# A change to a kernel

A Trainium2 kernel in Tile. Each change is traced through the code before it is run; then its result is given, and at the end why.

## The reference

~~~python
import jax, jax.numpy as jnp
from jax import lax
import numpy as np
D_MODEL = 1024
BATCH = 1
SEQ = 2048
DEPTH = 2
D_MIX = D_MODEL
GLA_HEADS = 4
GLA_DK = 64
GLA_DV = 128
GLA_WIDTH = GLA_HEADS * GLA_DV
GLA_KEY_WIDTH = GLA_HEADS * GLA_DK
GLA_GATE_RANK = 16
GLA_GATE_TEMP = 16.0
GLA_CHUNK = 64
MLA_HEADS = 4
MLA_NOPE = 128
MLA_ROPE = 64
MLA_QK = MLA_NOPE + MLA_ROPE
MLA_DV = 128
MLA_WIDTH = MLA_HEADS * MLA_DV
MLA_Q_RANK = 256
MLA_KV_RANK = 128
ROPE_THETA = 10000.0
Q_BLOCK = 128
EPS = 1e-6
IN_SPLITS = (GLA_KEY_WIDTH, GLA_KEY_WIDTH, GLA_WIDTH, GLA_GATE_RANK, GLA_WIDTH,
             MLA_Q_RANK, MLA_KV_RANK, MLA_ROPE, MLA_WIDTH)
D_IN = sum(IN_SPLITS)
kernel_name = "hymba_gla_mla_hybrid_trunk"
def rmsnorm(t, g):
    t32 = t.astype(jnp.float32)
    y = t32 * lax.rsqrt(jnp.mean(t32 * t32, axis=-1, keepdims=True) + EPS)
    return (y * g.astype(jnp.float32)).astype(t.dtype)
def apply_rope(t, cos, sin):
    half = t.shape[-1] // 2
    t32 = t.astype(jnp.float32)
    t1, t2 = t32[..., :half], t32[..., half:]
    return jnp.concatenate([t1 * cos - t2 * sin, t1 * sin + t2 * cos], axis=-1).astype(t.dtype)
def gla_mix(q, k, v, log_a, norm_g):
    B, S = q.shape[0], q.shape[1]
    n_chunks = S // GLA_CHUNK
    def to_chunks(t):
        return t.astype(jnp.float32).reshape(B, n_chunks, GLA_CHUNK, GLA_HEADS, -1).transpose(0, 3, 1, 2, 4)
    qc = to_chunks(q) * (GLA_DK ** -0.5)
    kc, vc, lac = to_chunks(k), to_chunks(v), to_chunks(log_a)
    b = jnp.cumsum(lac, axis=3)
    b_last = b[:, :, :, -1:, :]
    q_dec = qc * jnp.exp(b)
    k_inv = kc * jnp.exp(-b)
    k_end = kc * jnp.exp(b_last - b)
    causal = jnp.tril(jnp.ones((GLA_CHUNK, GLA_CHUNK), dtype=bool))
    a_intra = jnp.where(causal, jnp.einsum('bhnik,bhnjk->bhnij', q_dec, k_inv), 0.0)
    o_intra = jnp.einsum('bhnij,bhnjv->bhniv', a_intra, vc)
    chunk_update = jnp.einsum('bhnjk,bhnjv->bhnkv', k_end, vc)
    chunk_decay = jnp.exp(b_last[:, :, :, 0, :])
    def step(state, inp):
        decay, upd = inp
        return decay[..., None] * state + upd, state
    state0 = jnp.zeros((B, GLA_HEADS, GLA_DK, GLA_DV), jnp.float32)
    _, state_prev = lax.scan(step, state0,
                             (jnp.moveaxis(chunk_decay, 2, 0), jnp.moveaxis(chunk_update, 2, 0)))
    state_prev = jnp.moveaxis(state_prev, 0, 2)
    o_inter = jnp.einsum('bhnik,bhnkv->bhniv', q_dec, state_prev)
    o = (o_intra + o_inter).transpose(0, 2, 3, 1, 4).reshape(B, S, GLA_HEADS, GLA_DV)
    o = rmsnorm(o.astype(q.dtype), norm_g)
    return o.reshape(B, S, GLA_WIDTH)
def block_causal_attention(q, k, v):
    B, S = q.shape[0], q.shape[1]
    n_blocks = S // Q_BLOCK
    scale = MLA_QK ** -0.5
    kt = k.transpose(0, 2, 1, 3)
    vt = v.transpose(0, 2, 1, 3)
    qb = q.transpose(0, 2, 1, 3).reshape(B, MLA_HEADS, n_blocks, Q_BLOCK, MLA_QK).transpose(2, 0, 1, 3, 4)
    key_idx = jnp.arange(S)
    def one_block(args):
        q_blk, i = args
        s = jnp.einsum('bhqd,bhkd->bhqk', q_blk, kt).astype(jnp.float32) * scale
        q_idx = i * Q_BLOCK + jnp.arange(Q_BLOCK)
        s = jnp.where(key_idx[None, :] <= q_idx[:, None], s, -jnp.inf)
        p = jax.nn.softmax(s, axis=-1).astype(v.dtype)
        return jnp.einsum('bhqk,bhkd->bhqd', p, vt)
    o = lax.map(one_block, (qb, jnp.arange(n_blocks)))
    return o.transpose(1, 0, 3, 2, 4).reshape(B, S, MLA_HEADS * MLA_DV)
def setup_inputs(seed: int = 0) -> dict:
    key = jax.random.key(seed)
    ks = jax.random.split(key, 16)
    f32 = jnp.float32
    def w(k, shape, fan_in):
        return jax.random.normal(k, shape, f32) * (fan_in ** -0.5)
    def gain(k, shape):
        return 1.0 + 0.02 * jax.random.normal(k, shape, f32)
    x = jax.random.normal(ks[0], (BATCH, SEQ, D_MODEL), f32)
    offsets = jax.random.randint(ks[1], (BATCH, 1), 0, 1024, dtype=jnp.int32)
    positions = offsets + jnp.arange(SEQ, dtype=jnp.int32)[None, :]
    return {
        "x": x,
        "positions": positions,
        "norm_g": gain(ks[2], (DEPTH, D_MODEL)),
        "w_in": w(ks[3], (DEPTH, D_MODEL, D_IN), D_MODEL),
        "w_gla_gate_up": w(ks[4], (DEPTH, GLA_GATE_RANK, GLA_KEY_WIDTH), GLA_GATE_RANK),
        "b_gla_gate": 0.01 * jax.random.normal(ks[5], (DEPTH, GLA_KEY_WIDTH), f32),
        "gla_norm_g": gain(ks[6], (DEPTH, GLA_DV)),
        "mla_q_norm_g": gain(ks[7], (DEPTH, MLA_Q_RANK)),
        "w_uq": w(ks[8], (DEPTH, MLA_Q_RANK, MLA_HEADS * MLA_QK), MLA_Q_RANK),
        "mla_kv_norm_g": gain(ks[9], (DEPTH, MLA_KV_RANK)),
        "w_ukv": w(ks[10], (DEPTH, MLA_KV_RANK, MLA_HEADS * (MLA_NOPE + MLA_DV)), MLA_KV_RANK),
        "q_head_g": gain(ks[11], (DEPTH, MLA_QK)),
        "k_head_g": gain(ks[12], (DEPTH, MLA_QK)),
        "w_out": w(ks[13], (DEPTH, D_MIX, D_MODEL), D_MIX),
    }
def reference(x, positions, norm_g, w_in, w_gla_gate_up, b_gla_gate, gla_norm_g,
              mla_q_norm_g, w_uq, mla_kv_norm_g, w_ukv, q_head_g, k_head_g, w_out):
    B, S = x.shape[0], x.shape[1]
    split_idx = [int(v) for v in np.cumsum(IN_SPLITS)[:-1]]
    inv_freq = ROPE_THETA ** (-jnp.arange(0, MLA_ROPE, 2, dtype=jnp.float32) / MLA_ROPE)
    ang = positions.astype(jnp.float32)[..., None] * inv_freq
    cos = jnp.cos(ang)[:, :, None, :]
    sin = jnp.sin(ang)[:, :, None, :]
    for l in range(DEPTH):
        h = rmsnorm(x, norm_g[l])
        z = h @ w_in[l]
        (g_q, g_k, g_v, g_lr, g_gate,
         c_q, c_kv, k_pe, m_gate) = jnp.split(z, split_idx, axis=-1)
        gate_logit = (g_lr @ w_gla_gate_up[l] + b_gla_gate[l]).astype(jnp.float32)
        log_a = jax.nn.log_sigmoid(gate_logit) / GLA_GATE_TEMP
        o_gla = gla_mix(g_q.reshape(B, S, GLA_HEADS, GLA_DK),
                        g_k.reshape(B, S, GLA_HEADS, GLA_DK),
                        g_v.reshape(B, S, GLA_HEADS, GLA_DV),
                        log_a.reshape(B, S, GLA_HEADS, GLA_DK),
                        gla_norm_g[l])
        o_gla = o_gla * jax.nn.silu(g_gate)
        q = (rmsnorm(c_q, mla_q_norm_g[l]) @ w_uq[l]).reshape(B, S, MLA_HEADS, MLA_QK)
        kv = (rmsnorm(c_kv, mla_kv_norm_g[l]) @ w_ukv[l]).reshape(B, S, MLA_HEADS, MLA_NOPE + MLA_DV)
        k_nope, v = kv[..., :MLA_NOPE], kv[..., MLA_NOPE:]
        k_rope = jnp.broadcast_to(k_pe[:, :, None, :], (B, S, MLA_HEADS, MLA_ROPE))
        k = jnp.concatenate([k_nope, k_rope], axis=-1)
        q = rmsnorm(q, q_head_g[l])
        k = rmsnorm(k, k_head_g[l])
        q = jnp.concatenate([q[..., :MLA_NOPE], apply_rope(q[..., MLA_NOPE:], cos, sin)], axis=-1)
        k = jnp.concatenate([k[..., :MLA_NOPE], apply_rope(k[..., MLA_NOPE:], cos, sin)], axis=-1)
        o_mla = block_causal_attention(q, k, v) * jax.nn.silu(m_gate)
        x = x + jnp.concatenate([o_gla, o_mla], axis=-1) @ w_out[l]
    return x
_drawn_inputs = setup_inputs
def setup_inputs(seed=0):
    import zlib
    import numpy as np
    out = dict(_drawn_inputs(seed))
    spreads = {}
    factors = {'b_gla_gate': 8.0,
     'gla_norm_g': 4.583,
     'mla_q_norm_g': 8.0,
     'mla_kv_norm_g': 8.0,
     'q_head_g': 8.0,
     'k_head_g': 8.0}
    for name, (base, spread) in spreads.items():
        noise = np.random.default_rng([zlib.crc32(name.encode()), seed]).standard_normal(out[name].shape)
        drawn = base * np.exp(spread * noise) if base else spread * noise
        out[name] = __import__('jax').numpy.asarray(drawn.astype(out[name].dtype))
    for name, factor in factors.items():
        out[name] = (out[name] * factor).astype(out[name].dtype)
    return out
~~~

## The kernel

This version passes the check below. Parts that the changes do not touch are left out, as marked.

~~~python
import math
from contextlib import ExitStack
import numpy as np
import concourse.bass as bass
import concourse.tile as tile
from concourse import mybir
from concourse._compat import with_exitstack
F32 = mybir.dt.float32
F32R = mybir.dt.float32r
I32 = mybir.dt.int32
AF = mybir.ActivationFunctionType
ALU = mybir.AluOpType
AX = mybir.AxisListType
PSUM = bass.MemoryType.PSUM
DRAM = bass.MemoryType.DRAM
MARK = lambda nc, l: None
P = 128
S = 2048
D = 1024
NT = S // P
KT = D // P
DEPTH = 2
HEADS = 4
EPS = 1e-6
NUNITS = 12
QG = 256
NG = S // QG
NTP = 3
NQ = 4
NSTG = 3
WLX = (1, 0, 1)
YPX = 1
REST = 2.5
GST = 3
QPOS = [(0, 1), (0, 2), (0, 3)] + [(p, b) for p in range(1, 6) for b in (1, 3)] + [(6, 1), (6, 2), (6, 3)]
PRE = (1, 3, 5, 6)
PACE = [(2.4, 0.203, 1.9, 10.2, 3, 10),
        (2.1, 0.227, 5.8, 4.0, 3, 4)]
PEO = {mybir.EngineType.PE}
BOOT = {mybir.EngineType.PE, mybir.EngineType.Activation, mybir.EngineType.DVE}
C_ID, C_MASK, C_GM, C_TRI, C_IND, C_IF = 0, 128, 256, 384, 512, 514
C_TOT = 546
@with_exitstack
def trunk(ctx: ExitStack, tc: tile.TileContext, x, positions, norm_g, w_in, w_up, b_up, gla_g,
          mq_g, w_uq, mkv_g, w_ukv, q_g, k_g, w_out, consts, out):
    nc = tc.nc
    V, A, T, G = nc.vector, nc.scalar, nc.tensor, nc.gpsimd
    def dma(o, i):
        nc.sync.dma_start(out=o, in_=i)
    cp = ctx.enter_context(tc.tile_pool(name="cp", bufs=1))
    lp = ctx.enter_context(tc.tile_pool(name="lp", bufs=2))
    up = ctx.enter_context(tc.tile_pool(name="up", bufs=NUNITS))
    dp = ctx.enter_context(tc.tile_pool(name="dp", bufs=1, space=DRAM))
    cst = cp.tile([P, C_TOT], F32, name="cst")
    ident = cst[:, C_ID:C_ID + P]
    mask = cst[:, C_MASK:C_MASK + P]
    gmask = cst[:, C_GM:C_GM + P]
    tri_r = cp.tile([P, P], F32R, name="tri_r")
    ind = cst[:, C_IND:C_IND + 2]
    lat = cp.tile([P, 3, S], F32, name="lat")
    kpe = cp.tile([P, NT, 64], F32, name="kpe")
    cos = cp.tile([P, NT, 32], F32, name="cos")
    sin = cp.tile([P, NT, 32], F32, name="sin")
    nsin = cp.tile([P, NT, 32], F32, name="nsin")
    sspe = cp.tile([P, NT], F32, name="sspe")
    rstd = cp.tile([P, DEPTH, NT], F32, name="rstd")
    xd = [dp.tile([P, D], F32, name=f"xd{t}") for t in range(NT)]
    gd = [dp.tile([P, 512], F32, name=f"gd{t}") for t in range(NT)]
    yd = [dp.tile([P, KT, QG], F32, name=f"yd{g}") for g in range(NG)]
    qd = [dp.tile([P, HEADS, 2, 192], F32, name=f"qd{g}") for g in range(NG)]
    def unit(shape, dt, name):
        return up.tile(shape, dt, tag="u", name=name)
    def tr(o, i):
        k = i.shape[0]
        T.transpose(o, i, ident[:k, :k])
    def mm3(o, lh, ll, rh, rl, start, stop):
        T.matmul(o, lhsT=lh, rhs=rh, start=start, stop=False)
        T.matmul(o, lhsT=lh, rhs=rl, start=False, stop=False)
        T.matmul(o, lhsT=ll, rhs=rh, start=False, stop=stop)
    def rsq(pool, v, n, y, tag):
        l = pool.tile([P, n], F32, tag=tag + "l", name="rl")
        A.activation(out=l, in_=v, func=AF.Ln)
        y0 = pool.tile([P, n], F32, tag=tag + "y", name="ry")
        A.activation(out=y0, in_=l, func=AF.Exp, scale=-0.5)
        q = pool.tile([P, n], F32, tag=tag + "q", name="rq")
        V.tensor_tensor(out=q, in0=y0, in1=y0, op=ALU.mult)
        V.tensor_tensor(out=q, in0=q, in1=v, op=ALU.mult)
        V.tensor_scalar(out=q, in0=q, scalar1=-0.5, scalar2=1.5, op0=ALU.mult, op1=ALU.add)
        V.tensor_tensor(out=y, in0=y0, in1=q, op=ALU.mult)
    def addeps(v):
        V.tensor_scalar(out=v, in0=v, scalar1=EPS, scalar2=None, op0=ALU.add)
    def logsig(pool, z, n, tag, bufs=2, a=None):
        if a is None:
            a = pool.tile([P, n], F32, tag=tag, name="ls_a", bufs=bufs)
        A.activation(out=a, in_=z, func=AF.Abs)
        A.activation(out=a, in_=a, func=AF.Exp, scale=-1.0)
        A.activation(out=a, in_=a, func=AF.Ln, bias=1.0)
        V.scalar_tensor_tensor(out=a, in0=z, scalar=0.0, in1=a, op0=ALU.min, op1=ALU.subtract)
        return a
    def silu(pool, z, tag, a=None):
        a = logsig(pool, z, 512, tag, a=a)
        A.activation(out=a, in_=a, func=AF.Exp)
        V.tensor_tensor(out=a, in0=z, in1=a, op=ALU.mult)
        return a
    hd = [dp.tile([P, KT, P], F32, name=f"hd{t}") for t in range(NT)]
    od = [dp.tile([P, 512], F32, name=f"od{t}") for t in range(NT)]
    tc.keep_in_program_order(A.preload_act_table_set("natural_log_exp_and_others"))
    pos_i = sin.rearrange("p t c -> p (t c)")[0:NT, 0:P].bitcast(I32)
    pos_f = cos.rearrange("p t c -> p (t c)")[0:NT, 0:P]
    def rotary(pool, ps):
        tr(ps[:, 0:NT], pos_f)
        pos = pool.tile([P, NT], F32, name="pos", bufs=1)
        V.tensor_copy(pos, ps[:, 0:NT])
        ang = pool.tile([P, NT, 32], F32, tag="osn", name="ang")
        V.tensor_tensor(out=ang, in0=pos.unsqueeze(2).broadcast_to([P, NT, 32]),
                        in1=cst[:, C_IF:C_IF + 32].unsqueeze(1).broadcast_to([P, NT, 32]), op=ALU.mult)
        kk = pool.tile([P, NT, 32], F32, tag="osn", name="kk")
# ... lines 118 to 139 left out
    def rope(eng, pool, o, i, n, c, s, ns, tag, u=None):
        if u is None:
            u = pool.tile([P, n, 64], F32, tag=tag, name="ropeu", bufs=1)
        c2 = c.unsqueeze(2).broadcast_to([P, n, 2, 32])
        eng.tensor_tensor(out=u.rearrange("p n (a b) -> p n a b", a=2),
                          in0=i.rearrange("p n (a b) -> p n a b", a=2), in1=c2, op=ALU.mult)
        w = pool.tile([P, n, 64], F32, tag=tag + "w", name="ropew", bufs=1)
        eng.tensor_tensor(out=w[:, :, 0:32], in0=i[:, :, 32:64], in1=ns, op=ALU.mult)
        eng.tensor_tensor(out=w[:, :, 32:64], in0=i[:, :, 0:32], in1=s, op=ALU.mult)
        eng.tensor_tensor(out=o, in0=u, in1=w, op=ALU.add)
    def layer_g8(l):
        g8 = lp.tile([P, KT], F32, name="g8")
        dma(g8, norm_g[l].rearrange("(k p) -> p k", p=P))
        smalls[l]["g8"] = g8
    def layer_small(l):
        def sdma(o, i):
            (nc.gpsimd if l == 0 else nc.sync).dma_start(out=o, in_=i)
        r = smalls[l]
        r["glag"] = lp.tile([P, 1], F32, name="glag")
        sdma(r["glag"], gla_g[l].rearrange("(k p) -> p k", p=P))
        r["mqg"] = lp.tile([P, 2], F32, name="mqg")
        sdma(r["mqg"], mq_g[l].rearrange("(k p) -> p k", p=P))
        r["mkvg"] = lp.tile([P, 1], F32, name="mkvg")
        sdma(r["mkvg"], mkv_g[l].rearrange("(k p) -> p k", p=P))
        qk2 = lp.tile([P, 2], F32, name="qk2")
        sdma(qk2[:, 0:1], q_g[l, 0:P].rearrange("(k p) -> p k", p=P))
        sdma(qk2[:, 1:2], k_g[l, 0:P].rearrange("(k p) -> p k", p=P))
        r["gqk"] = lp.tile([P, 1], F32, name="gqk")
        r["gqr"] = lp.tile([P, 64], F32, name="gqr")
        sdma(r["gqr"], q_g[l, P:192].partition_broadcast(P))
        r["gkr"] = lp.tile([P, 64], F32, name="gkr")
        sdma(r["gkr"], k_g[l, P:192].partition_broadcast(P))
        w3 = lp.tile([96, 256], F32, name="w3", bufs=1)
# ... lines 173 to 176 left out
        r["w3"] = lp.tile([96, 256], F32R, name="w3r", bufs=1)
        def finish_w3():
            w = r["w3"]
            tc.keep_in_program_order(A.activation(out=w, in_=w3, func=AF.Copy))
            tc.keep_in_program_order(V.tensor_tensor(out=w[64:96, :], in0=w3[64:96, :], in1=w[64:96, :].bitcast(F32),
                                                     op=ALU.subtract))
        r["finish_w3"] = finish_w3
        def finish():
            sc = 192.0 ** -0.5
            tc.keep_in_program_order(V.tensor_tensor(out=r["gqk"], in0=qk2[:, 0:1], in1=qk2[:, 1:2], op=ALU.mult))
            tc.keep_in_program_order(V.tensor_scalar(out=r["gqk"], in0=r["gqk"], scalar1=sc, scalar2=None, op0=ALU.mult))
            tc.keep_in_program_order(V.tensor_scalar(out=r["gqr"], in0=r["gqr"], scalar1=sc, scalar2=None, op0=ALU.mult))
        r["finish"] = finish
    def wchunk(stage, kk, src, cols, n, name, scale, lo=None, us=None, halves=(0, 1)):
        us, pieces = wpieces(stage, kk, src, cols, n, name, scale, lo, us, halves)
        for load, split in pieces:
            load()
            split()
        return us
    def wpieces(stage, kk, src, cols, n, name, scale, lo=None, us=None, halves=(0, 1)):
# ... lines 197 to 199 left out
        def load(half, k0):
            if k0 == 0:
                for part in "hl":
                    us[part, half] = unit([P, 4, n], F32R, f"{name}_{part}{half}")
            st = sts[half, k0] = stage(half, k0)
            r0 = half * 512 + k0 * P
            for c, c_src, w in cols:
                dma(st[:, :, c:c + w], src[r0:r0 + kk * P, c_src:c_src + w].rearrange("(k p) c -> p k c", p=P))
        def split(half, k0):
            st = sts.pop((half, k0))
            hi, ll = us["h", half][:, k0:k0 + kk, :], us["l", half][:, k0:k0 + kk, :]
            if scale[0] == "rows":
                for k in range(kk):
                    g = scale[1][:, half * 4 + k0 + k:half * 4 + k0 + k + 1]
                    if lo is G and k % 2 == 1:
                        G.tensor_scalar(out=st[:, k, :], in0=st[:, k, :], scalar1=g, scalar2=None, op0=ALU.mult)
                        A.activation(out=hi[:, k, :], in_=st[:, k, :], func=AF.Copy)
                        G.tensor_tensor(out=ll[:, k, :], in0=st[:, k, :], in1=hi[:, k, :].bitcast(F32),
                                        op=ALU.subtract)
                        continue
                    A.activation(out=hi[:, k, :], in_=st[:, k, :], func=AF.Copy, scale=g)
                    V.scalar_tensor_tensor(out=ll[:, k, :], in0=st[:, k, :], scalar=g,
                                           in1=hi[:, k, :].bitcast(F32), op0=ALU.mult, op1=ALU.subtract)
            elif half == 0 and lo is V:
                A.activation(out=hi, in_=st, func=AF.Copy, scale=scale[1])
                V.scalar_tensor_tensor(out=ll, in0=st, scalar=scale[1], in1=hi.bitcast(F32),
                                       op0=ALU.mult, op1=ALU.subtract)
            else:
                if half == 0:
                    A.activation(out=st, in_=st, func=AF.Copy, scale=scale[1])
                A.activation(out=hi, in_=st, func=AF.Copy)
                lo.tensor_tensor(out=ll, in0=st, in1=hi.bitcast(F32), op=ALU.subtract)
        keys = [(half, k0) for half in halves for k0 in range(0, 4, kk)]
        return us, [(lambda i=i: load(*i), lambda i=i: split(*i)) for i in keys]
    def split_small(stage, src, n, g, hi, lo):
        sv = stage()[:, 0:n]
        dma(sv, src)
        A.activation(out=hi, in_=sv, func=AF.Copy, scale=g)
        V.scalar_tensor_tensor(out=lo, in0=sv, scalar=g, in1=hi.bitcast(F32), op0=ALU.mult, op1=ALU.subtract)
    def wk(us, k, n):
        return us["h", k // 4][:, k % 4, 0:n], us["l", k // 4][:, k % 4, 0:n]
    smalls = [{} for _ in range(DEPTH)]
    wi, wo = {}, {}
    COLS = {"mi": ([(0, 1552, 448), (448, 1024, 16)], 464), "qk": ([(0, 0, 512)], 512),
            "v": ([(0, 512, 512)], 512), "gt": ([(0, 1040, 512)], 512), "mg": ([(0, 2000, 512)], 512)}
    def pool_stage(pool, kk, tag="stg", bufs=3):
        return lambda n: (lambda half, k0: pool.tile([P, kk, 512], F32, tag=tag, name="stg", bufs=bufs)[:, :, 0:n])
    def wi_pieces(l, which, stage, kk=2, lo=None):
        cols, n = COLS[which]
        wi[which], pieces = wpieces(stage, kk, w_in[l], cols, n, f"w{which}{l}", ("rows", smalls[l]["g8"]),
                                    lo)
        return pieces
    def load_wi(l, which, wp):
        for load, split in wi_pieces(l, which, pool_stage(wp, 2)(COLS[which][1])):
            load()
            split()
    def boot_stage(which):
        got = {}
        def stage(half, k0):
            if half not in got:
                got[half] = unit([P, 4, COLS[which][1]], F32, f"boot{which}{half}")
            return got[half][:, k0:k0 + 2, :]
        return stage
    def block(o, hT, us, n, ins=None):
        for k in range(KT):
            MARK(nc, 'proj')
            wh, wl = wk(us, k, n)
            mm3(o[:, 0:n], hT[:, 0, k, :], hT[:, 1, k, :], wh, wl, k == 0, k == KT - 1)
            for f in (ins or {}).get(k, ()):
                f()
    def open_work(st, l):
        wp = st.enter_context(tc.tile_pool(name=f"wp{l}", bufs=2, reuse_waits="tile"))
        pp = st.enter_context(tc.tile_pool(name=f"pp{l}", bufs=1, space=PSUM, reuse_waits="tile"))
        return wp, pp
    def acc(pp, name):
        return pp.tile([P, 512], F32, tag="acc", name=name, bufs=4)
    def gps(pp, shape, name):
        return pp.tile(shape, F32, tag="g", name=name, bufs=3)
    def x_tile(wp, name):
        return wp.tile([P, D], F32, tag="x", name=name, bufs=3)
    def hT_tile(wp, name):
        return wp.tile([P, 2, KT, P], F32R, tag="hT", name=name)
    def pass1(l, wp, pp, w1):
        sm = smalls[l]
        lr = w1.tile([P, 2, 3, 32], F32R, name="lr", bufs=1)
        Z = w1.tile([P, 2, 256], F32, name="Z", bufs=1)
# ... lines 286 to 289 left out
        def prep_x(t):
            MARK(nc, f'prep{t}')
            xt = x_tile(wp, "xt")
            dma(xt, x[0, t * P:(t + 1) * P, :] if l == 0 else xd[t])
            xs[t] = xt
        def prep_r(t, n=2):
            if l == 0:
                v = w1.tile([P, 2], F32, tag="xv", name="xv")
                for i in range(n):
                    sq = wp.tile([P, D], F32, tag="stg", name="sq", bufs=3)
                    A.activation(out=sq, in_=xs[t + i], func=AF.Square, scale=1.0 / 32.0, accum_out=v[:, i:i + 1])
                addeps(v[:, 0:n])
                rsq(w1, v[:, 0:n], n, rstd[:, l, t:t + n], f"xr{n}")
            for i in range(n):
                V.tensor_scalar(out=xs[t + i], in0=xs[t + i], scalar1=rstd[:, l, t + i:t + i + 1], scalar2=None,
                                op0=ALU.mult)
        def prep_t(t, half, spare=False):
            MARK(nc, 'prep')
            if half == 0:
                hTs[t] = hT_tile(wp, "hT"), w1.tile([P, KT, P], F32, tag="hf", name="hf", bufs=1)
            xt, (hT, hf) = xs[t], hTs[t]
            ps = gps(pp, [P, 4, P], "tp") if spare else pp.tile([P, 4, P], F32, tag="tp", name="tp")
# ... lines 312 to 321 left out
        def lat_chain(t, mi):
# ... lines 323 to 326 left out
            v2 = w1.tile([P, 2], F32, name="v2")
            jk = w1.tile([P, 256], F32, tag="jk", name="jk", bufs=1)
# ... lines 329 to 334 left out
            r2 = w1.tile([P, 2], F32, name="r2")
            rsq(w1, v2, 2, r2, "lr2")
            ln = w1.tile([P, 512], F32, tag="vs", name="ln")
# ... lines 338 to 341 left out
        def lat_t(t):
            MARK(nc, f'latT{t}')
            ps = gps(pp, [P, 4, P], "tp")
            ln = lns.pop(t)
            for j in range(3):
                tr(ps[:, j, :], ln[:, j * P:(j + 1) * P])
            A.activation(out=lat[:, :, t * P:(t + 1) * P], in_=ps[:, 0:3, :], func=AF.Copy)
        def gates_a(t):
            MARK(nc, f'gate-a{t}')
            ps = gps(pp, [P, 4, P], "tp")
            tr(ps[0:96, 0, :], lr[:, t % 2].rearrange("p a b -> p (a b)").bitcast(F32))
            lrT = w1.tile([96, P], F32R, name="lrT", bufs=1)
            A.activation(out=lrT, in_=ps[0:96, 0, :], func=AF.Copy)
            lrTs[t] = lrT
        def gates_b(t):
            MARK(nc, f'gate-b{t}')
            lg = gps(pp, [P, 512], "lg")
            T.matmul(lg[:, 0:256], lhsT=lrTs.pop(t), rhs=sm["w3"], start=True, stop=True)
            la = logsig(w1, lg[:, 0:256], 256, "la", 1)
            lah = w1.tile([P, 2, 256], F32R, name="lah", bufs=1)
            A.activation(out=lah[:, 0, :], in_=la, func=AF.Copy)
            V.tensor_tensor(out=lah[:, 1, :], in0=la, in1=lah[:, 0, :].bitcast(F32), op=ALU.subtract)
            las[t] = la, lah
        def gates_c(t):
            MARK(nc, f'gate-c{t}')
            la, lah = las.pop(t)
            bp = gps(pp, [P, 512], "bp")
            for i in range(2):
# ... lines 370 to 373 left out
            ep = w1.tile([P, 256], F32, name="ep", bufs=1)
            en = w1.tile([P, 256], F32, name="en", bufs=1)
            es = w1.tile([P, 2, 2], F32, name="es", bufs=3)
# ... lines 377 to 381 left out
        def gla_b(t, qk):
            MARK(nc, f'gla-b{t}')
            ep, en, es = gts.pop(t)
            qkp = w1.tile([P, 512], F32, name="qkp", bufs=1)
            V.scalar_tensor_tensor(out=qkp[:, 0:256], in0=qk[:, 0:256], scalar=0.125, in1=ep,
# ... lines 387 to 389 left out
            if t > 0:
                dd = w1.tile([P, 2], F32, name="dd")
                V.tensor_tensor(out=dd, in0=es[:, :, 0], in1=e2p[0], op=ALU.mult)
                Tt = w1.tile([P, 2, 256], F32, name="Tt", bufs=1)
# ... lines 394 to 396 left out
                Tr = wp.tile([P, 2, 2, 256], F32R, tag="x", name="Tr", bufs=3)
                A.activation(out=Tr[:, 0], in_=Tt, func=AF.Copy)
                V.tensor_tensor(out=Tr[:, 1], in0=Tt, in1=Tr[:, 0].bitcast(F32), op=ALU.subtract)
            kq = wp.tile([P, 4, 256], F32R, tag="stg", name="kq", bufs=3)
# ... lines 401 to 404 left out
        def gla_qT(t):
            MARK(nc, f'gla-qT{t}')
            qkp, kq = glas[t]["qkp"], glas[t]["kq"]
            ps = gps(pp, [P, 4, P], "tp")
            for j in range(4):
                tr(ps[:, j, :], qkp[:, j * P:(j + 1) * P])
            qkT = w1.tile([P, 4, P], F32, name="qkT", bufs=1)
# ... lines 412 to 417 left out
        def gla_at(t):
            MARK(nc, f'gla-at{t}')
            qkT = glas[t]["qkT"]
            am = w1.tile([P, 4, P], F32, name="am", bufs=1)
            ats = [gps(pp, [P, 2, P], "at") for _ in range(2)]
            for p in range(2):
                for r in range(2):
# ... lines 425 to 431 left out
        def gla_v(t, vp):
            MARK(nc, f'gla-v{t}')
            vs = w1.tile([P, 512], F32, tag="vs", name="vs")
            A.activation(out=vs, in_=vp, func=AF.Copy)
            vr = wp.tile([P, 2, 512], F32R, tag="stg", name="vr", bufs=3)
            A.activation(out=vr[:, 0, :], in_=vp, func=AF.Copy)
            V.tensor_tensor(out=vr[:, 1, :], in0=vs, in1=vr[:, 0, :].bitcast(F32), op=ALU.subtract)
            glas[t]["vs"], glas[t]["vr"] = vs, vr
# ... lines 440 to 452 left out
        def gla_o(t):
            MARK(nc, f'gla-o{t}')
            gl = glas.pop(t)
            Tr, kq, am, vs = gl["Tr"], gl["kq"], gl["am"], gl["vs"]
            op = acc(pp, "op")
            if t > 0:
                for p in range(2):
                    qs, o = slice(p * P, (p + 1) * P), op[:, p * 256:(p + 1) * 256]
                    for i, (a, b) in enumerate(((0, 0), (0, 1), (1, 0))):
                        T.matmul(o, lhsT=kq[:, 2 + a, qs], rhs=Tr[:, b, p, :], start=(p == 0 and i == 0), stop=False,
                                 skip_group_check=True)
# ... lines 464 to 467 left out
            v4 = w1.tile([P, 4], F32, name="v4")
            jk = w1.tile([P, 256], F32, tag="jk", name="jk", bufs=1)
# ... lines 470 to 473 left out
            r4 = w1.tile([P, 4], F32, name="r4")
            rsq(w1, v4, 4, r4, "r4")
            osn = w1.tile([P, 512], F32, tag="osn", name="osn")
# ... lines 477 to 480 left out
        def tail(t):
            return {2: [lambda: gla_kv(t)], 4: [lambda: gla_o(t)]}
        def go(f, *a):
            return lambda: f(*a)
        def merge(*ds):
            r = {}
            for d in ds:
                for k, v in d.items():
                    r.setdefault(k, []).extend(v)
            return r
        boot = {}
        def pair(p):
            a, b = 2 * p, 2 * p + 1
            more = b + 1 < NT
            bt = [{k[1]: v for k, v in boot.items() if k[0] == i and p == 0} for i in range(4)]
            mi = acc(pp, "mi")
            block(mi, hTs[a][0], wi["mi"], 464,
                  merge(bt[0], tail(a - 1) if p else {}, {3: [go(prep_t, b, 0)], 6: [go(prep_t, b, 1)]} if p else
                        {1: [go(prep_t, b, 0)], 3: [go(prep_t, b, 1, True)]}))
            lat_chain(a, mi)
            if p == 0:
                sm["finish_w3"]()
                if l == 0:
                    A.activation(out=tri_r, in_=cst[:, C_TRI:C_TRI + P], func=AF.Copy)
            mi = acc(pp, "mi")
            block(mi, hTs[b][0], wi["mi"], 464, merge({3 if p else 5: [go(gates_a, a)], 5 if p else 7: [go(gates_b, a)]}, bt[1]))
            lat_chain(b, mi)
            if p == 1 and l == 0:
# ... lines 509 to 512 left out
            if not more:
                for which, blks in (("gt", (2, 3)), ("mg", (4, 5))):
                    pc = wi_pieces(l, which, pool_stage(wp, 2)(512))
                    for i, (load, split) in enumerate(pc):
                        wl.setdefault(blks[i // 2], {})[2 + 4 * (i % 2)] = [load, split]
            qk = acc(pp, "qk")
            block(qk, hTs[a][0], wi["qk"], 512,
                  merge({1: [go(lat_t, a)], 4: [go(gates_c, a)], 5: [go(gates_a, b)]}, bt[2], wl.get(2, {}),
                        {0: [go(prep_x, b + 1)]} if more else {}))
            gla_b(a, qk)
            vp = acc(pp, "vp")
            block(vp, hTs[a][0], wi["v"], 512,
                  merge({0: [go(gates_b, b)], 1: [go(lat_t, b)], 3: [go(gla_qT, a)], 6: [go(gla_at, a), go(gates_c, b)]}, bt[3],
                        wl.get(3, {})))
            gla_v(a, vp)
            qk = acc(pp, "qk")
            block(qk, hTs[b][0], wi["qk"], 512,
                  merge(tail(a), {0: [go(prep_x, b + 2), go(prep_r, b + 1)], 6: [go(prep_t, b + 1, 0)]} if more
                        else {0: [go(pass2.prep, l, wp, 0)]}, wl.get(4, {})))
            gla_b(b, qk)
            vp = acc(pp, "vp")
            block(vp, hTs[b][0], wi["v"], 512,
                  merge({3: [go(gla_qT, b)], 6: [go(gla_at, b)]},
                        {1: [go(prep_t, b + 1, 1)]} if more else {}, wl.get(5, {})))
            gla_v(b, vp)
        with tc.manual_schedule(engines=BOOT if l == 0 else PEO):
# ... lines 539 to 545 left out
                dma(cst[:, 0:C_MASK], consts[:, 0:C_MASK])
                prep_x(1)
                for load, _ in pm[1:]:
                    load()
                layer_small(0)
                for load, _ in pq:
                    load()
                dma(pos_i, positions.rearrange("a (t p) -> (a t) p", p=P))
                dma(cst[:, C_MASK:C_TOT], consts[:, C_MASK:C_TOT])
                prep_r(0, 1)
                pm[0][1]()
                prep_t(0, 0)
                prep_r(1, 1)
                pm[1][1]()
                prep_t(0, 1, True)
                pm[2][1]()
                pm[3][1]()
                pv[0][0]()
                pv[1][0]()
                boot.update({(0, 4): [pq[0][1]], (0, 6): [pq[1][1]], (1, 2): [pq[2][1]],
                             (1, 5): [pq[3][1], pv[2][0]], (2, 1): [pv[0][1], pv[3][0]], (2, 4): [pv[1][1]],
                             (2, 7): [pv[2][1]], (3, 2): [pv[3][1]]})
            else:
                prep_x(1)
                load_wi(l, "v", wp)
                prep_r(0)
                prep_t(0, 0)
                prep_t(0, 1, True)
            pair(0)
            sm["finish"]()
        for p in range(1, NT // 2):
            pair(p)
        gt = acc(pp, "gt")
        block(gt, pass2.hT[0], wi["gt"], 512, merge(tail(NT - 1), {0: [go(pass2.prep, l, wp, 1)]}))
        return gt
    class pass2:
        hT = {}
        @staticmethod
        def prep(l, wp, t):
            MARK(nc, f'prep{t}')
            hf = x_tile(wp, "hf2")
            dma(hf, hd[t].rearrange("p k c -> p (k c)"))
            hT = hT_tile(wp, "hT2")
            hv = hf.rearrange("p (k c) -> p k c", k=KT)
            A.activation(out=hT[:, 0], in_=hv, func=AF.Copy)
            V.tensor_tensor(out=hT[:, 1], in0=hv, in1=hT[:, 0].bitcast(F32), op=ALU.subtract)
            pass2.hT[t] = hT
        @staticmethod
        def run(l, wp, pp, w2, gt0):
            sm = smalls[l]
            go = lambda f, *a: (lambda: f(*a))
            qun = {}
            def alloc_q(h, g):
                if g // 2 not in qun:
                    qun[g // 2] = unit([P, 2, 4, QG], F32R, f"q{l}{g}")
                u = qun[g // 2]
                return u[:, g % 2, 0:2, :], u[:, g % 2, 2:4, :]
            stage = lambda name: wp.tile([P, 2, 512], F32, tag="stg", name=name, bufs=3)
            gens = Gens(l, w2, lambda name: acc(pp, name).rearrange("p (a b) -> p a b", a=2),
                        lambda: gps(pp, [P, 2, 256], "tp"), alloc_q,
                        lambda: stage("stg")[:, 0, :], 1)
            for b in range(NT // 4):
                ts_ = slice(4 * b, 4 * b + 4)
                rope(G, w2, kpe[:, ts_, :], kpe[:, ts_, :], 4, cos[:, ts_, :], sin[:, ts_, :], nsin[:, ts_, :],
                     "qr")
            uq = w2.tile([P, 2, 2, 768], F32R, name="uq", bufs=1)
            for k in range(2):
                for c in range(2):
                    cs = slice(c * 384, c * 384 + 384)
                    split_small(gens.ast, w_uq[l, k * P:(k + 1) * P, cs], 384, sm["mqg"][:, k:k + 1],
                                uq[:, 0, k, cs], uq[:, 1, k, cs])
            def queries(t):
                tok = slice(t * P, (t + 1) * P)
                lh = w2.tile([P, 2, P], F32R, tag="kh", name="lh", bufs=1)
                ll = w2.tile([P, 2, P], F32R, tag="kl", name="ll", bufs=1)
                G.tensor_copy(lh, lat[:, 0:2, tok])
                G.tensor_tensor(out=ll, in0=lat[:, 0:2, tok], in1=lh.bitcast(F32), op=ALU.subtract)
                v4 = w2.tile([P, HEADS], F32, name="vq")
                r4 = w2.tile([P, HEADS], F32, name="rq")
                qs = stage("qs").rearrange("p a b -> p (a b)")[:, 0:768].rearrange("p (h c) -> p h c", h=HEADS)
                qr = w2.tile([P, HEADS, 64], F32, name="qr", bufs=1)
                qps = []
                MARK(nc, f'Gq{t}')
                for c in range(2):
                    qp = acc(pp, "qp")[:, 0:384]
                    for k in range(2):
                        cs = slice(c * 384, c * 384 + 384)
                        mm3(qp, lh[:, k, :], ll[:, k, :], uq[:, 0, k, cs], uq[:, 1, k, cs], k == 0, k == 1)
                    qps += [qp[:, 0:192], qp[:, 192:384]]
                for h, qp in enumerate(qps):
                    A.activation(out=qs[:, h, :], in_=qp, func=AF.Square, scale=192.0 ** -0.5, accum_out=v4[:, h:h + 1])
                addeps(v4)
                rsq(w2, v4, HEADS, r4, "rq")
                for h, qp in enumerate(qps):
                    if h % 2:
                        V.tensor_scalar(out=qs[:, h, 0:128], in0=qp[:, 0:128], scalar1=r4[:, h:h + 1], scalar2=None,
                                        op0=ALU.mult)
                    else:
                        A.activation(out=qs[:, h, 0:128], in_=qp[:, 0:128], func=AF.Copy, scale=r4[:, h:h + 1])
                    V.scalar_tensor_tensor(out=qr[:, h, :], in0=qp[:, 128:192], scalar=r4[:, h:h + 1],
                                           in1=sm["gqr"], op0=ALU.mult, op1=ALU.mult)
                bc = lambda z: z[:, t:t + 1, :].broadcast_to([P, HEADS, 32])
                rope(G, w2, qs[:, :, 128:192], qr, HEADS, bc(cos), bc(sin), bc(nsin), "qr",
                     u=qs[:, :, 128:192])
                dma(qd[t // 2][:, :, t % 2, :], qs)
            ys = {}
            def gate_y(t, gt):
                MARK(nc, f'gla-s{t}')
                on = stage("on")[:, 0, :]
                dma(on, od[t])
                sg = silu(w2, gt, "sg")
                V.tensor_tensor(out=on, in0=on, in1=sg, op=ALU.mult)
                ys[t] = on
            def out_t(t):
                MARK(nc, f'gla-y{t}')
                y = ys.pop(t)
                ps = gps(pp, [P, 4, P], "tp")
                for j in range(4):
                    tr(ps[:, j, :], y[:, j * P:(j + 1) * P])
                yT = w2.tile([P, 4, P], F32, name="yT", bufs=1)
                A.activation(out=yT, in_=ps, func=AF.Copy)
                q0 = (t % 2) * P
                dma(yd[t // 2][:, 0:4, q0:q0 + P], yT)
            def gate_m(t, mg):
                if t == NT - 1:
                    z = unit([P, 2, 512], F32, f"z{l}")
                    A.activation(out=z[:, 0, :], in_=mg, func=AF.Copy)
                    gens.rest = z
                    return
                MARK(nc, f'silu{t}')
                sg = silu(w2, mg, "sg")
                dma(gd[t], sg)
            ins = {}
            def at(p, blk, k, f):
                ins.setdefault((p, blk), {}).setdefault(k, []).append(f)
            for t, (p, blk) in enumerate(QPOS):
                at(p, blk, 2, go(queries, t))
            for g, p in enumerate(PRE):
                at(p, 0, 2, go(gens.lat, 0, g))
                at(p, 0, 6, go(gens.kv, 0, g))
                pt = p if g < 2 else NT // 2 - 1
                at(pt, 2, 3 * (g % 2) + 1, go(gens.t, 0, g))
                at(pt, 2, 3 * (g % 2) + 2, go(gens.tr, 0, g))
            for p in range(NT // 2):
                a, b = 2 * p, 2 * p + 1
                more = b + 1 < NT
                if p:
                    at(p, 0, 0, go(pass2.prep, l, wp, b))
                at(p, 2, 5, go(out_t, a))
                if more:
                    at(p, 3, 0, go(pass2.prep, l, wp, b + 1))
                at(p, 3, 5, go(out_t, b))
                if p:
                    gt = acc(pp, "gt")
                    block(gt, pass2.hT[a], wi["gt"], 512, ins.get((p, 0)))
                else:
                    gt = gt0
                gate_y(a, gt)
                gt = acc(pp, "gt")
                block(gt, pass2.hT[b], wi["gt"], 512, ins.get((p, 1)))
                gate_y(b, gt)
                for i, t in ((2, a), (3, b)):
                    mg = acc(pp, "mg")
                    block(mg, pass2.hT[t], wi["mg"], 512, ins.get((p, i)))
                    gate_m(t, mg)
            return gens
    class Gens:
        def __init__(self, l, pool, alloc_acc, alloc_tp, alloc_q, alloc_st, wub):
            self.wub = wub
            self.l, self.pool, self.acc, self.tp, self.aq, self.ast = l, pool, alloc_acc, alloc_tp, alloc_q, alloc_st
            self.wus, self.kvs, self.qs, self.gst = {}, {}, {}, {}
        def load_wu(self, h):
            uk = self.pool.tile([P, 2, 256], F32R, name="uk", bufs=self.wub)
            split_small(self.ast, w_ukv[self.l, :, h * 256:(h + 1) * 256], 256, smalls[self.l]["mkvg"],
                        uk[:, 0, :], uk[:, 1, :])
            self.wus[h] = uk
        def lat(self, h, g):
            MARK(nc, f'Gl{h}{g}')
            l, pool = self.l, self.pool
            if h not in self.wus:
                self.load_wu(h)
            half, gl = g // 4, (g % 4) * QG
            tok = slice(g * QG, (g + 1) * QG)
            if gl == 0:
                self.kvs[h, "kn", half] = unit([P, 2, 1024], F32R, f"kn{l}{h}{half}")
                self.kvs[h, "v", half] = unit([P, 2, 8, P], F32R, f"v{l}{h}{half}")
                if half == 0:
                    self.kvs[h, "kr"] = unit([P, S], F32R, f"kr{l}{h}")
            st = pool.tile([P, 2, 384], F32, name="gst", bufs=GST if self.wub > 1 else 2)
            dma(st[:, :, 0:192], qd[g][:, h])
            kh = pool.tile([P, QG], F32R, tag="kh", name="kh", bufs=1)
            kl = pool.tile([P, QG], F32R, tag="kl", name="kl", bufs=1)
            A.activation(out=kh, in_=lat[:, 2, tok], func=AF.Copy)
            V.tensor_tensor(out=kl, in0=lat[:, 2, tok], in1=kh.bitcast(F32), op=ALU.subtract)
            self.gst[h, g] = st, kh, kl
        def kv(self, h, g):
            MARK(nc, f'Gk{h}{g}')
            pool = self.pool
            uk = self.wus[h]
            vv = self.kvs[h, "v", g // 4]
            st, kh, kl = self.gst[h, g]
            v2 = pool.tile([P, 2], F32, name="vk")
            r2 = pool.tile([P, 2], F32, name="rk")
            kvp = self.acc("kvp")
            for i in range(2):
                ts_ = slice(i * P, (i + 1) * P)
                mm3(kvp[:, i, :], kh[:, ts_], kl[:, ts_], uk[:, 0, :], uk[:, 1, :], True, True)
            for i in range(2):
                A.activation(out=st[:, i, 256:384], in_=kvp[:, i, 0:128], func=AF.Square, scale=192.0 ** -0.5,
                             accum_out=v2[:, i:i + 1])
            V.scalar_tensor_tensor(out=v2, in0=v2, scalar=EPS, in1=sspe[:, 2 * g:2 * g + 2],
                                   op0=ALU.add, op1=ALU.add)
            rsq(pool, v2, 2, r2, "rk")
            vh = vv[:, 0, 2 * (g % 4):2 * (g % 4) + 2, :]
            vl = vv[:, 1, 2 * (g % 4):2 * (g % 4) + 2, :]
# ... lines 761 to 767 left out
        def t(self, h, g):
# ... lines 769 to 772 left out
            kn = self.kvs[h, "kn", half]
            ps = self.tp()
            for i in range(2):
                tr(ps[:, 0, i * P:(i + 1) * P], st[:, i, 256:384])
# ... lines 777 to 785 left out
        def tr(self, h, g):
            MARK(nc, f'Gr{h}{g}')
            qn, qrr, st = self.gst.pop((h, g))
            kr = self.kvs[h, "kr"]
            tok = slice(g * QG, (g + 1) * QG)
            ps = self.tp()
            for i in range(2):
                tr(ps[:, 0, i * P:(i + 1) * P], st[:, i, 128:256])
# ... lines 794 to 801 left out
    def phase_b(l, pre):
        sm = smalls[l]
        goff, gratio, slead, slast, vlead, ypos = PACE[l]
        with tc.tile_pool(name=f"bp{l}", bufs=2, reuse_waits="tile") as bpl, \
                tc.tile_pool(name=f"bps{l}", bufs=1, space=PSUM, reuse_waits="tile") as bps:
            def alloc_q(h, g):
                q = bpl.tile([P, 4, QG], F32R, name="q", bufs=NQ)
                return q[:, 0:2, :], q[:, 2:4, :]
            gens = Gens(l, bpl, lambda name: bps.tile([P, 2, 256], F32, tag="acc", name=name, bufs=2),
                        lambda: bps.tile([P, 2, 256], F32, tag="tp", name="tp", bufs=NTP), alloc_q,
                        lambda: bpl.tile([P, 512], F32, tag="stg", name="stg", bufs=NSTG), 2)
# ... lines 813 to 817 left out
            def scores(h, g):
                qn, qrr = gens.qs.pop((h, g))
                kr = kvs[h, "kr"]
                rl = bpl.tile([P, 2], F32, name="rl", bufs=3)
# ... lines 822 to 824 left out
                for i in range(2):
# ... lines 826 to 833 left out
                    mx = bpl.tile([P, 5], F32, name="mx", bufs=3)
                    m = 1
                    for b in range(nbank):
# ... lines 837 to 840 left out
                        sp = bps.tile([P, 512], F32, tag="s", name="sp", bufs=7 - 2 - NTP)
# ... lines 842 to 858 left out
                    nm = bpl.tile([P, 1], F32, name="nm", bufs=3)
# ... lines 860 to 866 left out
            def values(h, g):
                MARK(nc, f'V{h}{g}')
                pu, rl = pts.pop((h, g))
                gt = bpl.tile([P, 2, P], F32, name="gt")
                for i in range(2):
# ... lines 872 to 876 left out
                o = bps.tile([P, QG], F32, tag="o", name="o")
                def tpose(kp):
                    last = kp == g
                    ps = bps.tile([P, 2, 256], F32, tag="tp", name="tp", bufs=NTP)
# ... lines 881 to 886 left out
                    ph = bpl.tile([P, 2, QG], F32R, name="ph", bufs=3)
                    pl = bpl.tile([P, 2, QG], F32R, name="pl", bufs=3)
# ... lines 889 to 902 left out
                for kp in range(g + 1):
# ... lines 904 to 908 left out
                    MARK(nc, f'V{h}{g}')
                    ph, pl = queue.pop(0)
                    for j in range(2):
                        kb = 2 * kp + j
# ... lines 913 to 919 left out
                    if kp == max(0, g - 2):
                        MARK(nc, f'V{h}{g}')
                        ps = bps.tile([P, 2, 256], F32, tag="tp", name="tp", bufs=NTP)
                        for i in range(2):
                            tr(ps[:, 0, i * P:(i + 1) * P], gt[:, i, :])
                        gT = bpl.tile([P, QG], F32, name="gT")
# ... lines 926 to 928 left out
                yT = bpl.tile([P, QG], F32, name="yT")
# ... lines 930 to 955 left out
            def pump(upto):
                while gtime[0] < upto and gdone[0] - max(k, npre) + 1 < NQ:
                    if nlat[0] + 1 < nst and steps[nlat[0] + 1][1] == 4 and vdone_n[0] < 8 * steps[nlat[0] + 1][0] - 1:
                        return
                    c = next(gs, None)
                    if c is None:
                        return
                    gtime[0] += c
            def gate_rest():
                z = pre.rest
                sg = silu(None, z[:, 0, :], "sg", a=z[:, 1, :])
                dma(gd[NT - 1], sg)
            def need(k):
                while gdone[0] < k:
                    gtime[0] += next(gs)
            WL = [G if z else None for z in WLX]
            YP = G if YPX else None
            def load_wo(c, half, lo=None):
                wo[c] = wchunk(lambda hf, k0: bpl.tile([P, 512], F32, tag="stg", name="stg", bufs=NSTG).unsqueeze(1),
                               1, w_out[l], [(0, c * 512, 512)], 512, f"wo{c}_{l}", ("gla", sm["glag"]), lo,
                               us=wo.get(c), halves=(half,))
            wo.clear()
            svt = 0.0
            vg_ = None
            for k, (h, g) in enumerate(steps):
                need(k + 1)
                if k == nst - 4:
# ... lines 983 to 1011 left out
            def ypre(t):
                yT = unit([P, 2, KT, P], F32R, f"yT{l}{t}")
                for hf in range(2):
                    ks = slice(hf * 4, hf * 4 + 4)
                    st = bpl.tile([P, 512], F32, tag="stg", name="stg", bufs=NSTG).rearrange("p (k c) -> p k c", k=4)
                    dma(st, yd[0][:, ks, t * P:(t + 1) * P])
                    A.activation(out=yT[:, 0, ks, :], in_=st, func=AF.Copy)
                    (YP or V).tensor_tensor(out=yT[:, 1, ks, :], in0=st, in1=yT[:, 0, ks, :].bitcast(F32), op=ALU.subtract)
                return yT
            yT = []
            for i, _ in enumerate(vg_):
                if i == ypos:
                    yT.append(ypre(0))
            yT.append(ypre(1))
            return yT
    def phase_c(l, wp, pp, yT01):
# ... lines 1028 to 1032 left out
        def yload(t):
            st = None
            if t > 1:
                st = wp.tile([P, KT, P], F32, tag="stg", name="yst", bufs=3)
                q0 = (t % 2) * P
                dma(st, yd[t // 2][:, :, q0:q0 + P])
            xt = x_tile(wp, "xo")
            dma(xt, x[0, t * P:(t + 1) * P, :] if l == 0 else xd[t])
            ys[t] = st, xt
        def yprep(t):
            st, xt = ys[t]
            if t < 2:
                ys[t] = yT01[t], xt
                return
            yT = hT_tile(wp, "yTs")
            A.activation(out=yT[:, 0], in_=st, func=AF.Copy)
            V.tensor_tensor(out=yT[:, 1], in0=st, in1=yT[:, 0].bitcast(F32), op=ALU.subtract)
            ys[t] = yT, xt
        def half(t, c, ins):
            yT, xt = ys[t]
            ps = acc(pp, "co")
            block(ps, yT, wo[c], 512, ins)
            V.tensor_tensor(out=xt[:, c * 512:(c + 1) * 512], in0=ps, in1=xt[:, c * 512:(c + 1) * 512], op=ALU.add)
# ... lines 1056 to 1059 left out
            if more:
                dma(xd[t], xt)
                v = wp.tile([P, 1], F32, tag="xv", name="xv")
                sq = wp.tile([P, D], F32, tag="stg", name="sq", bufs=3)
# ... lines 1064 to 1066 left out
            else:
                dma(out[0, t * P:(t + 1) * P, 512:1024], xt[:, 512:1024])
        go = lambda f, *a: (lambda: f(*a))
        wm = []
        yload(0)
# ... lines 1072 to 1074 left out
        for p in range(NT // 2):
            a, b = 2 * p, 2 * p + 1
            last = b + 1 == NT
            if p == 1 and more:
                wm = wi_pieces(l + 1, "mi", pool_stage(wp, 2)(COLS["mi"][1]))
            wl = [go(lambda f: (f[0](), f[1]()), wm.pop(0))] if wm else []
            half(a, 0, {0: [go(yprep, b)] if p else [], 4: wl})
            half(b, 0, None)
            if last and more:
                load_wi(l + 1, "qk", wp)
            half(a, 1, {} if last else {0: [go(yload, b + 1)]})
            half(b, 1, {} if last else {0: [go(yprep, b + 1), go(yload, b + 2)]})
    pre = None
    for l in range(DEPTH + 1):
        with ExitStack() as st:
            wp, pp = open_work(st, l)
            with tc.manual_schedule(engines=PEO):
                if l > 0:
                    phase_c(l - 1, wp, pp, yT01)
                if l < DEPTH:
                    with tc.tile_pool(name=f"w1{l}", bufs=2, reuse_waits="tile") as w1:
                        gt = pass1(l, wp, pp, w1)
                    with tc.tile_pool(name=f"w2{l}", bufs=2, reuse_waits="tile") as w2:
# ... lines 1098 to 1100 left out
_INS = ["x", "positions", "norm_g", "w_in", "w_gla_gate_up", "b_gla_gate", "gla_norm_g", "mla_q_norm_g", "w_uq",
# ... lines 1102 to 1116 left out
def kernel(**inputs):
# ... lines 1118 to 1121 left out
    for name in _INS:
        a = np.ascontiguousarray(inputs[name])
        arrays[f"in_{name}"] = a
        args.append(nc.dram_tensor(f"in_{name}", a.shape, mybir.dt.from_np(a.dtype), kind="ExternalInput").ap())
    arrays["in_consts"] = _consts()
    args.append(nc.dram_tensor("in_consts", (P, C_TOT), F32, kind="ExternalInput").ap())
    args.append(nc.dram_tensor("out", (1, S, D), F32, kind="ExternalOutput").ap())
# ... lines 1129 to 1133 left out
~~~

## The check

Each version is built for the chip and then run in the instruction-level simulator with its race detector on. The run must end, and the outputs must be finite and agree with the reference within bounds. A version can fail by a data race, a semaphore race, a deadlock, NaN or inf, wrong values, a read of memory that it has not written, or a refusal by the build. The simulator fills memory that was never written with NaN and refuses most reads of bytes that still belong to an earlier tile. Tile gives a tile its slot at its first write; tiles of one tag take their slots in the order in which the code first writes them, while other ready work may be reordered; a deadlock over slots is found when the kernel is built. The race detector takes semaphore waits and drains, with what follows from them, as order. Queue order serves between TensorE's matmuls and transposes, except in the row-tile case below; on another engine it does not order a compute instruction's write after an earlier compute instruction's read, whatever the distance. It also counts as data races, when nothing orders them, two engines on one PSUM bank and 32-partition quadrant, reads included; two matmuls from different row tiles of one tiling mode into one bank and quadrant; and two Pool instructions in which different Q7 cores both read or both write the same 16 partitions, the cores being counted from each operand's start partition. A wait on an engine's compute instruction covers its earlier compute instructions. Most reads of SBUF or PSUM bytes last written under another tensor's name are refused, padding included.

## Change 1, to the kernel above

~~~diff
--- before.py
+++ after.py
@@ -32,7 +32,8 @@
 YPX = 1
 REST = 2.5
 GST = 3
-QPOS = [(0, 1), (0, 2), (0, 3)] + [(p, b) for p in range(1, 6) for b in (1, 3)] + [(6, 1), (6, 2), (6, 3)]
+QPOS = [(0, 3), (1, 1), (1, 3), (2, 0)] + [(p, b) for p in range(2, 7) for b in (1, 3)] + [(7, 0), (7, 1)]
+QK = (6, 2)
 PRE = (1, 3, 5, 6)
 PACE = [(2.4, 0.203, 1.9, 10.2, 3, 10),
         (2.1, 0.227, 5.8, 4.0, 3, 4)]
@@ -614,12 +615,16 @@
                     cs = slice(c * 384, c * 384 + 384)
                     split_small(gens.ast, w_uq[l, k * P:(k + 1) * P, cs], 384, sm["mqg"][:, k:k + 1],
                                 uq[:, 0, k, cs], uq[:, 1, k, cs])
-            def queries(t):
+            qlats = {}
+            def qlat(t):
                 tok = slice(t * P, (t + 1) * P)
                 lh = w2.tile([P, 2, P], F32R, tag="kh", name="lh", bufs=1)
                 ll = w2.tile([P, 2, P], F32R, tag="kl", name="ll", bufs=1)
                 G.tensor_copy(lh, lat[:, 0:2, tok])
                 G.tensor_tensor(out=ll, in0=lat[:, 0:2, tok], in1=lh.bitcast(F32), op=ALU.subtract)
+                qlats[t] = lh, ll
+            def queries(t):
+                lh, ll = qlats.pop(t)
                 v4 = w2.tile([P, HEADS], F32, name="vq")
                 r4 = w2.tile([P, HEADS], F32, name="rq")
                 qs = stage("qs").rearrange("p a b -> p (a b)")[:, 0:768].rearrange("p (h c) -> p h c", h=HEADS)
@@ -627,7 +632,7 @@
                 qps = []
                 MARK(nc, f'Gq{t}')
                 for c in range(2):
-                    qp = acc(pp, "qp")[:, 0:384]
+                    qp = (acc(pp, "qp") if c else pp.tile([P, 512], F32, tag="tp", name="qp"))[:, 0:384]
                     for k in range(2):
                         cs = slice(c * 384, c * 384 + 384)
                         mm3(qp, lh[:, k, :], ll[:, k, :], uq[:, 0, k, cs], uq[:, 1, k, cs], k == 0, k == 1)
@@ -678,14 +683,15 @@
             ins = {}
             def at(p, blk, k, f):
                 ins.setdefault((p, blk), {}).setdefault(k, []).append(f)
-            for t, (p, blk) in enumerate(QPOS):
-                at(p, blk, 2, go(queries, t))
             for g, p in enumerate(PRE):
                 at(p, 0, 2, go(gens.lat, 0, g))
                 at(p, 0, 6, go(gens.kv, 0, g))
                 pt = p if g < 2 else NT // 2 - 1
                 at(pt, 2, 3 * (g % 2) + 1, go(gens.t, 0, g))
                 at(pt, 2, 3 * (g % 2) + 2, go(gens.tr, 0, g))
+            for t, (p, b) in enumerate(QPOS):
+                at(p - (b == 0), (b - 1) % 4, QK[0], go(qlat, t))
+                at(p, b, QK[1], go(queries, t))
             for p in range(NT // 2):
                 a, b = 2 * p, 2 * p + 1
                 more = b + 1 < NT
~~~

### Trace

1. The diff, hunk by hunk.
   - `QPOS` gets a new list of 16 (pair, block) positions; `QK = (6, 2)` is new; `PRE` stays `(1, 3, 5, 6)`.
   - `queries` is split. `qlat(t)` writes `lh` and `ll` (tags `kh`, `kl`, SBUF, bufs=1) and stores them in `qlats[t]`; `queries(t)` pops them.
   - The first `qp` of each query tile moves from tag `acc` to tag `tp` of pool `pp` (PSUM). The second stays on `acc`.
   - The `QPOS` loop moves below the `PRE` loop, and registers `qlat` in the preceding block at k=6 and `queries` at k=2.

2. Are there 16 positions, and does each hook run? The list is (0,3),(1,1),(1,3),(2,0), then (2,1),(2,3),(3,1),(3,3),(4,1),(4,3),(5,1),(5,3),(6,1),(6,3), then (7,0),(7,1): 4+10+2 = 16 = NT. Block (0,0) is not run with `ins`, because `gt0` comes from pass1. The earliest `qlat` sits at (0,2), since (0-0, (3-1)%4) = (0,2). For b=0, p-1 and (0-1)%4 = 3 give (1,3) and (6,3). For (1,1) it is (1,0), which runs because `if p:` holds. No hook falls in (0,0).

3. Does each `queries(t)` find its `qlats[t]`, with one slot of `kh`/`kl`? First: qlat(0) at (0,2) k=6, queries(0) at (0,3) k=2. Middle: queries(2) at (1,3) k=2, qlat(3) at (1,3) k=6, queries(3) at (2,0) k=2, qlat(4) at (2,0) k=6, queries(4) at (2,1) k=2. Last: qlat(14) at (6,3) k=6, queries(14) at (7,0) k=2, qlat(15) at (7,0) k=6, queries(15) at (7,1) k=2. Lifetimes never overlap among the queries.

4. Does `gens.lat`, which takes the same tags at (p,0) k=2 and is read by `kv` at (p,0) k=6, cut into a live `lh`? It runs at p = 1, 3, 5, 6. The b=0 queries, whose `lh` is live across the block boundary into (p,0), are at p = 2 and 7, neither in `PRE`. For b=1, `qlat` is registered at (p,0) k=6 after `kv`, because the `PRE` loop now comes first, so the matmuls of `kv` reading `kh` are written before the new `lh`. The slot wait points backwards only; no cycle appears here.

5. Does PSUM still fit, and can `tp` stall? `acc` has 4 bufs, `g` has 3, and `tp` has the pool default of 1, already sized by `[P, 4, P]` = 2 KiB in pass1. That is 8 banks. In the printed pass2 code the other transposes use `gps`, so `tp` serves only the first `qp`. Its readers are the Square, the scaled copies and the `scalar_tensor_tensor` of the same call, so the next tile's first write waits on finished work. The slice 0:384 is 1536 bytes, one bank. Its two head slices are read by ScalarE and VectorE as before, and the Trainium skill's Tile-independent rule for PSUM is one engine per bank and quadrant at a time; Tile serializes same-bank pairs within a tensor. `mm3` with start at k=0 and stop at k=1 keeps one group in that bank.

6. Are the operands of `qlat` legal and written? `G.tensor_copy(lh, lat[:, 0:2, tok])` and the subtraction work on SBUF only. `lat` is fully written in pass1 by `lat_t`. Both Pool instructions start at partition 0 on all operands, so each core reads only its own 16 partitions. Among the added Pool neighbours are the `rope` instructions of an earlier query, on other tiles. This closes.

7. Who consumes what the queries produce, and when? `queries(t)` ends with `dma(qd[t // 2][:, :, t % 2, :], qs)`. The consumer is `gens.lat(0, g)` with `dma(st[:, :, 0:192], qd[g][:, h])`. Since `qd[g]` is `[P, HEADS, 2, 192]`, `qd[g][:, 0]` is `[P, 2, 192]`: both token halves. So `lat(0, g)` needs queries 2g and 2g+1 written earlier. The question is whether the new positions keep this.

8. Before the change: t=0 at (0,1), t=1 at (0,2); `lat(0,0)` at (PRE[0], 0) = (1,0) k=2, which follows both. After the change: t=0 at (0,3) k=2, t=1 at (1,1) k=2. `lat(0,0)` is still at (1,0) k=2, one block before `queries(1)`. The DMA therefore takes `qd[0][:, 0, 1, :]` before anything has written it. In layer 0 no earlier layer wrote those bytes either, and `qd0` is a bufs=1 DRAM tile of its own name.

9. Could Tile order the read after the later write? Its dependencies follow code order: a read written before a write becomes a write-after-read edge, so the write in `queries(1)` waits for the premature read. No reordering can help. The hazard is certain, not a race.

10. The other groups: g=1 at (3,0) k=2 needs t=2 at (1,3) and t=3 at (2,0), both earlier. g=2 at (5,0) needs t=4 at (2,1) and t=5 at (2,3). g=3 at (6,0) needs t=6 at (3,1) and t=7 at (3,3). Groups 4 to 7 of head 0 come after pass2, as far as the printed lines show (`all_gens` is left out). Only g=0 breaks. In layer 1 the same read would return layer 0's query for tile 1, a stale value, but layer 0 comes first.

11. Does the missing half matter? `st[:, 1, 0:192]` holds the query for tokens 128 to 255 of head 0. The printed line `tr(ps[:, 0, i * P:(i + 1) * P], st[:, i, 128:256])` in `tr` transposes i=1 columns 128:192, which are part of the unwritten half. `gens.tr(0,0)` runs at (1,2) k=2, after `queries(1)` at (1,1), but `st` was filled earlier and is not loaded again in the printed lines. The contents are the NaN fill if the read is let through.

12. Weighing. The tag sharing, the `tp` bank and the hook order close. The riskiest moved read, `qd[0]` in `gens.lat(0, 0)`, does not: on every schedule it precedes the first write of its second half. The forecast is a failure by a read of never-written DRAM memory in layer 0, with NaN on the way as the nearest alternative label for the same fault.

Verdict before the run: it reads memory that it has not written, or goes out of bounds (chance of passing: 3 in 100).

### Result

The version produced NaN or inf.

~~~text
NonfiniteError: qd0_115 has 24576 nan elements, 50%
~~~

## Trying a fix

Step 8 found it: `qd0_115` is `qd[0]`, read at (1,0) for head 0. That read spans 128·2·192 = 49152 elements, and its unwritten half is the message's 24576, or 50%. Both queries must precede (1,0); delaying `lat` to (2,0) would meet the `lh` still live there.

~~~diff
--- before.py
+++ after.py
@@ -33,5 +33,5 @@
 REST = 2.5
 GST = 3
-QPOS = [(0, 3), (1, 1), (1, 3), (2, 0)] + [(p, b) for p in range(2, 7) for b in (1, 3)] + [(7, 0), (7, 1)]
+QPOS = [(0, 2), (0, 3), (1, 1), (1, 3)] + [(p, b) for p in range(2, 7) for b in (1, 3)] + [(7, 0), (7, 1)]
 QK = (6, 2)
 PRE = (1, 3, 5, 6)
~~~

Queries 0 and 1 now write both halves of `qd[0]` before (1,0). The list keeps 16 entries, and tiles 2 and 3 precede (3,0). Each `lh` is consumed before the next tile of tag `kh`; `qlat(2)` at (1,0) k=6 follows `kv(0,0)`. No pool grows. The remaining risk is a second fault in the `tp` bank or in slot order that the NaN hid, which looks small. Chance of passing: 90 in 100.

The patched version passed the check.

The run confirms that both halves of `qd[0]` are written before their read; no chip ran the patched version. The patch cures the fault. It gives up part of the delay of tiles 0 to 3, yet each still stands later than before the change. "Both queries must precede (1,0)" holds only while `PRE[0]` stays 1: by the printed code a later read would also follow both producers, provided that no query's `lh` and no other group's `kh` is live there and that group 0 still precedes group 1, which relies on the tiles that `lat(0, 0)` allocates. Splitting the hooks and moving `qp` to `tp` were tested only together.

## Why change 1 failed

The deciding rule is that a consumer must be written in the code after every producer of the bytes it reads: tracking can only hold a later write behind an earlier read. The rule comes from code order and Tile's tracking; the NaN comes from the simulator's fill. Before the change, `QPOS` opened with (0,1) and (0,2), both ahead of `PRE[0]`. A chip would be harmed: layer 0 would use whatever HBM held there. That was not run.

The trace in hindsight. The forecast was right about the cause; the result shows it as NaN, which step 12 held as the nearest alternative to a refused read. Step 8 decided it, and steps 9 and 10 hold. On the doubt in step 11, the message reports the fill in the source of the read; it does not show the fill reaching `st` or `tr`. It does not reach the stale read of layer 1 in step 10, which stays not run. Step 10 left groups 4 to 7 to the left-out `all_gens`. The pass of the patched version bears out steps 3 to 6 in what they say of slots, hook order and the `tp` bank, for positions close to those traced.

To carry over. When a table of hook positions delays producers, list for each consumer in the companion table (here `PRE` against `QPOS`) the position of every producer of the buffer it reads, both halves included, since a read written before its producer is never put after it.
